# A change to a kernel

A Trainium2 kernel in raw Bass for eight cores. Each change is traced through the code before it is run; then its result is given, and at the end why.

## The inputs

From the reference program:

~~~python
D_MODEL = 1024
BATCH = 16
SEQ = 2048
DEPTH = 1
DEC_BATCH = 8
DEC_SEQ = 32
PAST_LEN = 1024
CHUNK = 64
PLE_DIM = 256
EPS = 1e-6
NEG_INF = -1e30
N_HEADS_A = 16
HEAD_DIM_A = 64
ATT_WIDTH = N_HEADS_A * HEAD_DIM_A
LEFT_CHUNKS = 8
ATT_PAST = LEFT_CHUNKS * CHUNK
BAND = ATT_PAST + CHUNK
REL_CLIP = 128
SSM_EXPAND = 2
D_INNER = SSM_EXPAND * D_MODEL
SSM_HEAD_DIM = 64
N_HEADS_S = D_INNER // SSM_HEAD_DIM
N_GROUPS = 4
HEADS_PER_GROUP = N_HEADS_S // N_GROUPS
D_STATE = 128
SSM_CONV = 4
CONV_DIM = D_INNER + 2 * N_GROUPS * D_STATE
D_FF = 3 * D_MODEL
FFN_CONV = 3
IN_SIZES = (ATT_WIDTH, ATT_WIDTH, ATT_WIDTH, D_INNER, CONV_DIM, N_HEADS_S, 2 * D_MODEL)
N_IN = 3 * ATT_WIDTH + D_INNER + CONV_DIM + N_HEADS_S + 2 * D_MODEL
def setup_inputs(seed: int = 0) -> dict:
    key = jax.random.key(seed)
    ks = jax.random.split(key, 40)
    f32 = jnp.float32
    def nrm(k, shape, s):
        return s * jax.random.normal(k, shape, f32)
    l_att = min(ATT_PAST, PAST_LEN)
    dt0 = jnp.exp(jax.random.uniform(ks[20], (DEPTH, N_HEADS_S), f32, math.log(1e-3), math.log(1e-1)))
    dt_bias = dt0 + jnp.log(-jnp.expm1(-dt0))
    a_log = jnp.log(jax.random.uniform(ks[21], (DEPTH, N_HEADS_S), f32, 1.0, 16.0))
    return {
        'x_prompt': nrm(ks[0], (BATCH, SEQ, D_MODEL), 1.0),
        'x_sample': nrm(ks[1], (DEC_BATCH, DEC_SEQ, D_MODEL), 1.0),
        'cache_k': nrm(ks[2], (DEPTH, DEC_BATCH, l_att, N_HEADS_A, HEAD_DIM_A), 1.0),
        'cache_v': nrm(ks[3], (DEPTH, DEC_BATCH, l_att, N_HEADS_A, HEAD_DIM_A), 1.0),
        'state_ssm': nrm(ks[4], (DEPTH, DEC_BATCH, N_HEADS_S, SSM_HEAD_DIM, D_STATE), 0.1),
        'state_conv_ssm': nrm(ks[5], (DEPTH, DEC_BATCH, SSM_CONV - 1, CONV_DIM), 1.0),
        'state_conv_ffn': nrm(ks[6], (DEPTH, DEC_BATCH, FFN_CONV - 1, 2 * D_FF), 1.0),
        'p_prompt': nrm(ks[7], (DEPTH, BATCH, SEQ, PLE_DIM), 1.0),
        'p_sample': nrm(ks[8], (DEPTH, DEC_BATCH, DEC_SEQ, PLE_DIM), 1.0),
        'g_mix': 1.0 + nrm(ks[9], (DEPTH, D_MODEL), 0.05),
        'w_in': nrm(ks[10], (DEPTH, D_MODEL, N_IN), D_MODEL ** -0.5),
        'b_gate': nrm(ks[11], (DEPTH, 2 * D_MODEL), 0.01),
        'g_q': 1.0 + nrm(ks[12], (DEPTH, HEAD_DIM_A), 0.05),
        'g_k': 1.0 + nrm(ks[13], (DEPTH, HEAD_DIM_A), 0.05),
        'rel_bias': nrm(ks[14], (DEPTH, N_HEADS_A, 2 * REL_CLIP + 1), 0.1),
        'conv_ssm_w': nrm(ks[15], (DEPTH, SSM_CONV, CONV_DIM), SSM_CONV ** -0.5),
        'conv_ssm_b': nrm(ks[16], (DEPTH, CONV_DIM), 0.01),
        'dt_bias': dt_bias,
        'a_log': a_log,
        'd_skip': 1.0 + nrm(ks[17], (DEPTH, N_HEADS_S), 0.1),
        'g_ssm': 1.0 + nrm(ks[18], (DEPTH, D_INNER), 0.05),
        'w_proj_a': nrm(ks[19], (DEPTH, ATT_WIDTH, D_MODEL), ATT_WIDTH ** -0.5),
        'w_proj_b': nrm(ks[22], (DEPTH, D_INNER, D_MODEL), D_INNER ** -0.5),
        'w_out': nrm(ks[23], (DEPTH, D_MODEL, D_MODEL), D_MODEL ** -0.5),
        'g_ffn': 1.0 + nrm(ks[24], (DEPTH, D_MODEL), 0.05),
        'w_up': nrm(ks[25], (DEPTH, D_MODEL, 2 * D_FF), D_MODEL ** -0.5),
        'ffn_conv_w': nrm(ks[26], (DEPTH, FFN_CONV, 2 * D_FF), FFN_CONV ** -0.5),
        'ffn_conv_b': nrm(ks[27], (DEPTH, 2 * D_FF), 0.01),
        'w_down': nrm(ks[28], (DEPTH, D_FF, D_MODEL), D_FF ** -0.5),
        'g_ple': 1.0 + nrm(ks[29], (DEPTH, D_MODEL), 0.05),
        'w_ple_gate': nrm(ks[30], (DEPTH, D_MODEL, D_MODEL), D_MODEL ** -0.5),
        'w_ple': nrm(ks[31], (DEPTH, PLE_DIM, D_MODEL), PLE_DIM ** -0.5),
    }
~~~

## The kernel

This version passes the check below. Parts that the changes do not touch are left out, as marked.

~~~python
import numpy as np
from contextlib import ExitStack
import concourse.bass as bass
import concourse.mybir as mybir
from concourse.bass_utils import run_bass_kernel_spmd
F32 = mybir.dt.float32
BF16 = mybir.dt.bfloat16
AF = mybir.ActivationFunctionType
ALU = mybir.AluOpType
AX = mybir.AxisListType
EPS = 1e-6
D = 1024
# ... lines 13 to 24 left out
    def at(self, t, u=0, back=0):
        return self.handle, self.step * max(0, t * self.per + u + 1 - back)
    def inc(self, t, u=0):
        assert self.count == t * self.per + u, (self.handle, self.count, t, u)
        self.count += 1
        return self.handle, self.step
# ... lines 31 to 33 left out
        self.sample = kind == 's'
        self.bs = 32 if self.sample else 128
        self.nb = 1 if self.sample else 4
        self.ncol = self.bs * self.nb
        self.first = self.sample or ti == 0
        self.last = self.sample or ti == NT - 1
        self.t0 = 0 if self.sample else ti * 512
        self.cur = 0 if self.sample else ti % 2
# ... lines 42 to 65 left out
def build(SEQ, NSEQ=2, SAMPLE=True):
    NT = SEQ // 512
# ... lines 68 to 73 left out
    xp = din("xp", [NSEQ, SEQ, D])
    ppT = din("ppT", [NSEQ, 256, SEQ])
    xsm = din("xsm", [32, D])
# ... lines 77 to 108 left out
    W_V, W_Q, W_DT, W_X, W_Z = 0, 2, 6, (7, 8, 10, 11, 13, 15), (9, 12, 14, 16)
    Z_AFTER = (6, 7, 9, 10, 13, 14, 16, 17, 18, 19, 21, 22, 23, 23, 23, 23)
    W_G = len(plan)
    plan += [[(w_in, 0, 8, 8224 + 512 * i, 512)] for i in range(4)]
    W_PA = len(plan)
    plan += [[(w_pa, 0, 8, 512 * i, 512)] for i in range(2)]
    W_PB = len(plan)
# ... lines 116 to 118 left out
    W_U = len(plan)
    plan += [[(w_up, 0, 8, 256 * i, 256), (w_up, 0, 8, 3072 + 256 * i, 256)] for i in range(12)]
    W_D = len(plan)
# ... lines 122 to 136 left out
    tiles = [Tile(s * NT + ti, 'p', s, ti, NT) for s in range(NSEQ) for ti in range(NT)]
    if SAMPLE:
        tiles.append(Tile(len(tiles), 's', 0, 0, NT))
    for i, T in enumerate([T for T in tiles if T.last]):
        T.e = i
    NTILES = len(tiles)
    n = 0
    for T in tiles:
        T.ub = n
        n += 8 * T.nu
    stg_base, n = [], 0
    for T in tiles:
# ... lines 149 to 151 left out
    with ExitStack() as st:
        def sb(name, shape, dt):
            return st.enter_context(nc.sbuf_tensor(name, list(shape), dt))
        def sig(name, per, step=1):
            return Sig(st.enter_context(nc.semaphore(name)), per, step)
        xt = sb("xt", [128, 4, D], F32)
        hTw = sb("hTw", [128, 8, 516], BF16)
        hT = hTw[:, :, 4:516]
        past = sb("past", [128, 8, 8], BF16)
        R3 = sb("R3", [128, 8192], BF16)
# ... lines 162 to 165 left out
        R1 = sb("R1", [128, 24, 512], BF16)
        SCR = sb("SCR", [128, 5120], F32)
        hst = sb("hst", [128, 2048], F32)
        hbf = sb("hbf", [128, 2048], BF16)
        Et = sb("Et", [128, 16, 256], BF16)
        wsl = [sb("wsl%d" % i, [128, 4096], BF16) for i in range(NSLOT)]
        xhalo = sb("xhalo", [128, 24, 3], F32)
        uhalo = sb("uhalo", [128, 48, 2], F32)
        cst = sb("cst_sb", [128, NCST], F32)
        mk = sb("mk_sb", [128, 6, 128], BF16)
# ... lines 176 to 182 stand in the diff
        rec = sb("rec", [128, 8], F32)
        PS = st.enter_context(nc.psum_tensor("PS", [128, 4096], F32))
        def bank(i):
            return PS[:, i * 512:(i + 1) * 512]
# ... lines 187 to 199 left out
        ya_tm = [R3[:, 7168 + i * 512: 7168 + (i + 1) * 512].rearrange("p (b h d) -> p b h d", b=4, h=2) for i in range(2)]
        vbh = [v[:, :, :].rearrange("p b (h c) -> p b h c", c=66) for v in vb]
# ... lines 202 to 205 left out
            return PS[:, i * 512:(i + 2) * 512].rearrange("p (h c) -> p h c", h=2)[:, :, 0:260].rearrange("p h (b c) -> p h b c", c=65)
        def yt2(m):
# ... lines 208 to 214 stand in the diff
        xnb = [scr_b(2048, 1024), scr_b(18432, 1024)]
        junk = scr_b(0, 1024)
# ... lines 217 to 251 left out
        l_cst, l_mk, l_id, l_bx = (sig(n, 1, 16) for n in ("l_cst", "l_mk", "l_id", "l_bx"))
        l_hst, l_ck = (sig(n, 1, 16) for n in ("l_hst", "l_ck"))
        l_cv = sig("l_cv", 4, 16)
# ... lines 255 to 267 stand in the diff
        p_v, a_v, d_vst = (sig(n, 8) for n in ("p_v", "a_v", "d_vst"))
        p_z, a_z = sig("p_z", 16), sig("a_z", 16)
        p_x, a_xc, d_xt, a_xs = sig("p_x", 24), sig("a_xc", 24), sig("d_xt", 72), sig("a_xs", 24)
        p_dt, d_dt = sig("p_dt", 1), sig("d_dt", 1)
        p_sc, a_ex, d_pt, p_pv = (sig(n, 1) for n in ("p_sc", "a_ex", "d_pt", "p_pv"))
        d_rec, d_nm, p_yt, d_ya = (sig(n, 8) for n in ("d_rec", "d_nm", "p_yt", "d_ya"))
        a_dt, d_ac, p_cum, a_cum, d_spl, d_w2 = sig("a_dt", 3), sig("d_ac", 4), sig("p_cum", 2), sig("a_cum", 1), sig("d_spl", 10), sig("d_w2", 1)
# ... lines 275 to 283 left out
        p_d, p_dk, d_d = sig("p_d", 8), sig("p_dk", 4), sig("d_d", 8)
        p_p, a_p, d_p = sig("p_p", 8), sig("a_p", 8), sig("d_p", 16)
        p_end, a_end, o_end = sig("p_end", 6), sig("a_end", 6), sig("o_end", 6, 16)
        def w_loads(i):
            return sum(len(plan[k]) if k < NPLAN else 1 for k in range(i % NSLOT, i + 1, NSLOT))
        def last_use(t, j):
# ... lines 290 to 310 left out
            if j < W_P:
                half, kg = divmod(j - W_D, 3)
                return p_d.at(t, (half + 1) * T.nb - 1) if kg == 2 else p_dk.at(t, 2 * half + kg)
            return p_p.at(t, T.nb - 1 if j == W_P else 2 * T.nb - 1)
        def pe_program(pe):
# ... lines 316 to 321 left out
            def mm_tm(out, slot, src, b, bs, nk=8, ncols=512, koff=0, start=True, stop=True):
                ins = None
                for kc in range(nk):
                    ins = pe.matmul(out, lhsT=src[:, koff + kc, b * 128: b * 128 + bs], rhs=slot[:, kc, 0:ncols],
                                    start=(start and kc == 0), stop=(stop and kc == nk - 1))
                return ins
# ... lines 328 to 331 left out
            def rms_T(T, w, b):
                u = T.nb * w + b
                pe.wait_ge(*d_xn.at(T.t, u))
                pe.wait_ge(*d_hT.at(T.t, u, back=2))
                ins = None
                for kc in range(8):
                    ins = pe.transpose(out=bankb(6 + b % 2)[:, kc * 128: kc * 128 + T.bs], in_=xnb[b % 2][0:T.bs, kc * 128:(kc + 1) * 128],
                                       identity=identb[0:T.bs, 0:T.bs])
                ins.then_inc(*p_xT.inc(T.t, u))
            def qk_norm(T, c):
                t, ncol = T.t, T.ncol
                pe.wait_ge(*a_qsq.at(t, c))
                pe.wait_ge(*a_qln.at(t, c, back=2))
                pe.matmul(bank(2 + 5 * (c % 2))[:, 0:ncol], lhsT=blk1, rhs=sqb[c % 2][:, 0:ncol], start=True, stop=True).then_inc(*p_qn.inc(t, c))
                if c >= 8 and T.last:
                    pe.wait_ge(*d_knf.at(T.e, c - 8))
                    pe.wait_ge(*a_kst.at(T.e, c - 8, back=1))
                    ins = None
                    for b in range(T.nb):
                        ins = pe.transpose(out=bank(4)[0:T.bs, b * 128:(b + 1) * 128], in_=knf[:, T.cols(b)], identity=identf[:, :])
# ... lines 352 to 364 stand in the diff
                        pe.wait_ge(*d_hT.at(T.t, b))
                    if u >= 2:
                        pe.wait_ge(*a_v.at(T.t, u - 2))
                        if T.last:
# ... lines 369 to 384 stand in the diff
                    if c >= 1:
                        qk_norm(T, c - 1)
                qk_norm(T, 15)
            def z_unit(T, u):
                blk, b = divmod(u, T.nb)
                slot = weights(T, W_Z[blk])
                if u >= 2:
                    pe.wait_ge(*a_z.at(T.t, u - 2))
                mm_tm(bank(6 + u % 2)[0:T.bs, :], slot, hT, b, T.bs).then_inc(*p_z.inc(T.t, u))
            def dt_proj(T):
                slot, ins = weights(T, W_DT), None
# ... lines 396 to 398 left out
            def conv_half(T, pair, slot, c, width, half):
                t0, ins = 5 - width + 256 * half, None
# ... lines 401 to 411 left out
            def x_proj(T):
# ... lines 413 to 419 left out
                for c in range(24):
                    slot = weights(T, W_X[c // 4])
# ... lines 422 to 444 left out
            def values(T, j):
                nq, hp, p, first = T.bs, j // T.nu, pT[j % 3], j % T.nu == 0
# ... lines 447 to 612 left out
            def merge(T):
                t, ncol, bs, nb = T.t, T.ncol, T.bs, T.nb
                for c in range(16):
                    if c % 4 == 0:
                        slot = weights(T, W_G + c // 4)
# ... lines 618 to 621 left out
                for c in range(8):
                    if c % 4 == 0:
                        slot = weights(T, W_PA + c // 4)
# ... lines 625 to 630 left out
                for c in range(8):
                    if c % 2 == 0:
                        slot = weights(T, W_PB + c // 2).rearrange("p k (h n) -> p (k h) n", h=2)
# ... lines 634 to 640 left out
                for u in range(2 * nb):
                    b, half = divmod(u, 2)
# ... lines 643 to 649 left out
            def ffn(T):
# ... lines 651 to 657 left out
                for c in range(24):
                    if c % 2 == 0:
                        slot = weights(T, W_U + c // 2).rearrange("p k (h n) -> p (k h) n", h=2)
# ... lines 661 to 664 left out
                    for k in range(2):
# ... lines 666 to 671 left out
                        else:
                            if u >= 4:
                                conv_half(T, u % 4, slot[:, 8 * k:8 * k + 8, :], c % 2, 3, 0)
                            conv_half(T, u % 4, slot[:, 8 * k:8 * k + 8, :], c % 2, 3, 1).then_inc(*p_u.inc(t, u))
                for half in range(2):
                    for kg in range(3):
                        slot = weights(T, W_D + 3 * half + kg)
                        pe.wait_ge(*d_gu.at(t, 8 * kg + 7))
                        for b in range(nb):
                            if half == 1 and kg == 0:
                                pe.wait_ge(*d_d.at(t, b))
                            elif kg == 0 and b % 2 == 0:
                                pe.wait_ge(*d_ut.at(t, 2 * (44 + b // 2) + 1))
                            ins = mm_tm(bank(b)[0:bs, :], slot, R1, b, bs, koff=8 * kg, start=(kg == 0), stop=(kg == 2))
                            if kg == 2:
# ... lines 687 to 693 stand in the diff
                for u in range(2 * nb):
                    half, b = divmod(u, nb)
                    if b == 0:
                        slotg = weights(T, W_P + 2 * half)
                    if u == 0:
                        slotp = weights(T, W_P + 1)[:, 0:4, :].rearrange("p (k h) n -> p h k n", h=2)
                    if half == 0:
                        if b + 1 < nb:
                            rms_T(T, 2, b + 1)
                        pe.wait_ge(*d_hT.at(t, 2 * nb + b))
                    bg = 2 * (b % 2)
                    if u >= 2:
                        pe.wait_ge(*d_p.at(t, 2 * (u - 2)))
                    elif u == 1 and nb == 1:
# ... lines 708 to 713 stand in the diff
                for q in range(4):
                    ins = None
# ... lines 716 to 718 left out
                    ins.then_inc(*p_end.inc(e, q))
                pe.transpose(out=bank(4)[0:72, 0:128], in_=xhalo[:, :, :].rearrange("p c r -> p (c r)"), identity=identf[:, :]).then_inc(*p_end.inc(e, 4))
# ... lines 721 to 726 stand in the diff
                dt_proj(T)
                x_proj(T)
                attention(T)
# ... lines 730 to 754 stand in the diff
                act.activation(out=sqb[c % 2][:, 0:ncol], in_=bank((0, 1, 5, 6)[c % 4])[:, 0:ncol], func=AF.Square).then_inc(*a_qsq.inc(t, c))
            def qk_B(T, c):
                t, ncol, i = T.t, T.ncol, c % 2
                act.wait_ge(*p_qn.at(t, c))
                act.wait_ge(*d_qk.at(t, c, back=2))
                act.activation(out=rs[i][:, 0:ncol], in_=bank(2 + 5 * i)[:, 0:ncol], func=AF.Ln, scale=1.0 / 64, bias=EPS).then_inc(*a_qln.inc(t, c))
                act.wait_ge(*a_qln.at(t, c))
                act.activation(out=rs[i][:, 0:ncol], in_=rs[i][:, 0:ncol], func=AF.Exp, scale=-0.5).then_inc(*a_qrs.inc(t, c))
                if c >= 8 and T.last:
# ... lines 764 to 767 left out
                    act.activation(out=stg[0:T.bs, n % 2, 0:T.nb * 128], in_=bank(4)[0:T.bs, 0:T.nb * 128], func=AF.Copy).then_inc(*a_kst.inc(T.e, c - 8))
            def v_evac(T):
# ... lines 770 to 783 stand in the diff
                t = T.t
                for c in range(24):
                    act.wait_ge(*p_x.at(t, c))
                    act.wait_ge(*a_xs.at(t, c, back=3))
                    act.activation(out=cv_out(T, cacc[c % 3]), in_=cv_in(T, c % 3, 0), func=AF.Identity, scale=C('cw', c * 4), bias=C('cb', c)).then_inc(*a_xc.inc(t, c))
# ... lines 789 to 857 left out
            def ssd_norm(T, b):
                t, nt = T.t, T.bs
                sc = ssb[0:nt, 8 + 4 * (b % 2):12 + 4 * (b % 2)]
# ... lines 861 to 908 left out
            def ffn(T):
                t = T.t
                for c in range(24):
                    for k in range(2):
# ... lines 913 to 916 left out
                        act.activation(out=cv_out(T, cac[k][c % 3]), in_=cv_in(T, u % 4, 0), func=AF.Identity, scale=C('fw', ch * 3), bias=C('fb', ch)).then_inc(*a_uc.inc(t, u))
                    if c >= 1:
                        gelu(T, c - 1)
# ... lines 920 to 926 stand in the diff
                    if u >= 2:
                        act.wait_ge(*d_p.at(T.t, 2 * (u - 2) + 1))
# ... lines 929 to 934 stand in the diff
                    w, rows = (512, 128) if q < 4 else (128, 72 if q == 4 else 96)
                    act.wait_ge(*p_end.at(e, q))
                    act.activation(out=est[0:rows, q * 512:q * 512 + w], in_=bank(q)[0:rows, 0:w], func=AF.Copy).then_inc(*a_end.inc(e, q))
            act.wait_ge(*d_const.at(0, 0))
# ... lines 939 to 950 stand in the diff
                    if c >= 1:
# ... lines 952 to 954 left out
                attention(T)
# ... lines 956 to 977 stand in the diff
                if w < 2 and b == 3:
                    dve.wait_ge(*d_hT.at(t, u))
                    dve.wait_ge(*d_past.at(t, 2 * w))
                    dve.tensor_copy(out=past[:, :, 4 * w:4 * w + 3 - w], in_=hTw[:, :, 513 + w:516]).then_inc(*d_past.inc(t, 2 * w + 1))
            def qk(T, c):
                t, ncol, i = T.t, T.ncol, c % 2
# ... lines 984 to 989 stand in the diff
                    dve.scalar_tensor_tensor(out=knf[:, 0:ncol], in0=src, scalar=g, in1=rs[i][:, 0:ncol], op0=ALU.mult, op1=ALU.mult).then_inc(*d_knf.inc(T.e, c - 8))
                dve.scalar_tensor_tensor(out=dst, in0=src, scalar=g, in1=rs[i][:, 0:ncol], op0=ALU.mult, op1=ALU.mult).then_inc(*d_qk.inc(t, c))
            def v_out(T):
                for u in range(2 * T.nb):
                    n = stg_base[T.e] + u
                    dve.wait_ge(*a_v.at(T.t, u))
                    if n >= 2:
                        dve.wait_ge(*o_st[n % 2].at(n // 2 - 1))
                    dve.tensor_copy(out=stg[0:T.bs, n % 2, :], in_=bank(u % 2)[0:T.bs, :]).then_inc(*d_vst.inc(T.e, u))
            def x_conv(T):
                t, n = T.t, 32 if T.sample else 256
                if T.sample:
                    dve.wait_ge(*a_end.at(T.e - 1, 5))
# ... lines 1003 to 1005 left out
                for c in range(24):
                    dve.wait_ge(*a_xc.at(t, c))
                    if T.last:
                        dve.tensor_copy(out=xhalo[:, c, :], in_=cv2(c % 3)[:, 0 if T.sample else 1, n:n + 3])
                    for k in range(3):
                        if k:
                            dve.wait_ge(*d_xt.at(t, 3 * c + k - 1))
                        dve.scalar_tensor_tensor(out=cv_out(T, cacc[c % 3]), in0=cv_in(T, c % 3, k + 1), scalar=C('cw', c * 4 + k + 1),
                                                 in1=cv_out(T, cacc[c % 3]), op0=ALU.mult, op1=ALU.add).then_inc(*d_xt.inc(t, 3 * c + k))
            def att_p(T, j):
# ... lines 1016 to 1018 left out
                for (c, w, e0, nk) in T.units[j % T.nu][1]:
                    pv = p[0:nk, :, c:c + w]
                    ins = dve.tensor_tensor(out=pv, in0=pv, in1=Et[0:nk, 2 * hp:2 * hp + 2, e0:e0 + w], op=ALU.mult)
# ... lines 1022 to 1048 left out
            def dt_sums(T):
                t, nt, nb, n = T.t, T.bs, T.nb, 32 * T.nb
                cs, ln = bank(7)[0:n, 0:nt], bank(7)[0:n, 128:128 + nt]
                a0, a1, a2, b0, b1, b2 = (v[0:n, 0:nt] for v in t3)
# ... lines 1053 to 1144 left out
            def merge(T):
                t, ncol, bs, nb = T.t, T.ncol, T.bs, T.nb
                for c in range(8):
                    dve.wait_ge(*p_pa.at(t, c))
                    dve.tensor_tensor(out=t1[:, c, 0:ncol], in0=bank(c % 2)[:, 0:ncol], in1=R1[:, c, 0:ncol], op=ALU.mult).then_inc(*d_pa.inc(t, c))
                for c in range(8):
# ... lines 1151 to 1153 left out
                    dve.tensor_tensor(out=tmpB[c % 2][:, 0:ncol], in0=bank(c % 2)[:, 0:ncol], in1=R1[:, 8 + c, 0:ncol], op=ALU.mult).then_inc(*d_pb.inc(t, 2 * c))
                    dve.wait_ge(*d_pb.at(t, 2 * c))
                    dve.tensor_tensor(out=mT[:, c, 0:ncol], in0=t1[:, c, 0:ncol], in1=tmpB[c % 2][:, 0:ncol], op=ALU.add).then_inc(*d_pb.inc(t, 2 * c + 1))
# ... lines 1157 to 1162 stand in the diff
                        rms_A(T, 1, b - 1)
                    if half == 1 and b >= 2:
                        rms_B(T, 1, b - 2)
                if nb > 1:
                    rms_B(T, 1, nb - 2)
                rms_A(T, 1, nb - 1)
                rms_B(T, 1, nb - 1)
            def geglu(T, c):
                dve.wait_ge(*a_gl.at(T.t, c))
                dve.tensor_tensor(out=R1[:, c, 0:T.ncol], in0=gl[c % 2][:, 0:T.ncol], in1=cac[1][c % 3][:, 0:T.ncol], op=ALU.mult).then_inc(*d_gu.inc(T.t, c))
            def ffn(T):
                t, bs, nb, n = T.t, T.bs, T.nb, 32 if T.sample else 256
                for c in range(24):
                    for k in range(2):
# ... lines 1177 to 1180 left out
                        for tap in range(1, 3):
                            if tap == 2:
                                dve.wait_ge(*d_ut.at(t, 2 * u))
                            dve.scalar_tensor_tensor(out=acc, in0=cv_in(T, u % 4, tap), scalar=C('fw', ch * 3 + tap),
                                                     in1=acc, op0=ALU.mult, op1=ALU.add).then_inc(*d_ut.inc(t, 2 * u + tap - 1))
# ... lines 1186 to 1188 left out
                for u in range(2 * nb):
                    half, b = divmod(u, nb)
                    dve.wait_ge(*p_d.at(t, u))
                    xs = xt[0:bs, b, half * 512:(half + 1) * 512]
                    dve.tensor_tensor(out=xs, in0=xs, in1=bank(b)[0:bs, :], op=ALU.add).then_inc(*d_d.inc(t, u))
                    if half == 1:
                        if b >= 2:
                            rms_B(T, 2, b - 2)
# ... lines 1197 to 1203 stand in the diff
                    i = b % 2
                    dve.wait_ge(*a_p.at(t, u))
                    dve.tensor_tensor(out=sgt[i][0:bs, :], in0=sgt[i][0:bs, :], in1=bank(2 * i + 1)[0:bs, :], op=ALU.mult).then_inc(*d_p.inc(t, 2 * u))
# ... lines 1207 to 1212 stand in the diff
            dve.wait_ge(*a_const.at(0, 0))
            dve.memset(Et[64:128, :, 0:64], 0.0).then_inc(*d_const.inc(0, 1))
            dve.wait_ge(*a_const.at(0, 1))
            dve.tensor_scalar(out=aneg, in0=aneg, scalar1=-1.0, scalar2=None, op0=ALU.mult).then_inc(*d_const.inc(0, 2))
            for i in range(2):
                dve.memset(vbh[i][:, :, :, 64:65], 1.0).then_inc(*d_const.inc(0, 3 + i))
            dve.wait_ge(*l_mk.at(0))
# ... lines 1220 to 1237 stand in the diff
                    qk(T, c)
                x_conv(T)
                attention(T)
# ... lines 1241 to 1247 stand in the diff
                while issued[0] < min(T.t * NPLAN + upto, NTILES * NPLAN):
                    i = issued[0]
# ... lines 1250 to 1285 left out
            for T in tiles:
# ... lines 1287 to 1300 left out
                else:
                    pool.dma_start(out=pet[:], in_=ppT[T.s, :, T.t0:T.t0 + 512].rearrange("(c p) t -> p c t", p=128)).then_inc(*l_pe.inc(T.t))
                load_weights(T, W_G + NSLOT + 2)
                pool.wait_ge(*d_yb.at(T.t, 4 * T.nb - 1))
                pool.memset(vbh[1 - T.cur][:, :, :, 64:65], 1.0).then_inc(*g_one.inc(T.t))
                load_weights(T, NPLAN)
        def sp_program(sp):
            def x_load(T, b):
                if T.sample:
                    if b == 0:
# ... lines 1311 to 1316 stand in the diff
                    sp.wait_ge(l_w[s].handle, 16 * w_loads(j))
                    sp.dma_start(out=wscr[j, :, 0:block_len(j)], in_=wsl[s][:, 0:block_len(j)]).then_inc(*o_w[s].inc(j // NSLOT))
            def seg_rows(T):
                t, nt, nb = T.t, T.bs, T.nb
                n = 32 * nb
                sp.wait_ge(*p_seg.at(t, 0, back=1))
                sp.wait_ge(*d_spl.at(t, 9))
                sp.dma_start(out=sscr[0:n, :, 0:nt], in_=scr_b(2048, 768)[0:n, :].rearrange("p (k i) -> p k i", k=6)[:, :, 0:nt]).then_inc(*o_seg.inc(t))
                sp.wait_ge(*o_seg.at(t))
# ... lines 1326 to 1331 left out
            def kv_store(T):
                bs, nb = T.bs, T.nb
                k_dst, v_dst = (ksm, vsm) if T.sample else (kp[T.s], vp[T.s])
                for u in range(2 * nb):
                    n = stg_base[T.e] + u
                    blk, b = divmod(u, nb)
                    sp.wait_ge(*d_vst.at(T.e, u))
                    sp.dma_start(out=v_dst[b * 128:b * 128 + bs, blk * 512:(blk + 1) * 512], in_=stg[0:bs, n % 2, :]).then_inc(*o_st[n % 2].inc(n // 2))
                for hp in range(8):
                    n = stg_base[T.e] + 2 * nb + hp
# ... lines 1342 to 1348 stand in the diff
                    return
# ... lines 1350 to 1358 stand in the diff
                    sp.wait_ge(*a_end.at(T.e, q))
                    if q < 4:
                        dst, src = sd[q * 512:(q + 1) * 512, :].rearrange("(j p) n -> p j n", p=128), est[:, q * 512:(q + 1) * 512].rearrange("p (j n) -> p j n", j=4)
                    elif q == 4:
                        dst, src = cd.rearrange("r (c f) -> c r f", f=128), est[0:72, 2048:2176]
                    else:
                        dst, src = fd.rearrange("r (c f) -> c r f", f=128), est[0:96, 2560:2688]
                    sp.dma_start(out=dst, in_=src).then_inc(*o_end.inc(T.e, q))
# ... lines 1367 to 1372 stand in the diff
                if T.sample:
                    sp.wait_ge(*a_end.at(T.e - 1, 5))
                    sp.dma_start(out=hst[:], in_=st_ssmT).then_inc(*l_hst.inc(0))
                    for b in range(1, 4):
                        sp.wait_ge(*o_y[b].at(T.t - 1))
                    for i in range(3):
                        sp.dma_start(out=xt[32 * i:32 * i + 3, 1, :], in_=st_conv[:, 1024 * i:1024 * (i + 1)]).then_inc(*l_xh.inc(0, i))
                        sp.dma_start(out=xt[32 * i:32 * i + 2, 2:4, :], in_=st_ffn[:, 2048 * i:2048 * (i + 1)].rearrange("p (a c) -> p a c", a=2)).then_inc(*l_uh.inc(0, i))
                if T.t == 0:
                    spill(0, W_DT)
                if T.last:
                    kv_store(T)
                if T.t == 0:
                    spill(W_DT, W_G)
# ... lines 1387 to 1393 stand in the diff
                sp.wait_ge(*o_st[i].at(o_st[i].count - 1))
            sp.wait_ge(*o_end.at(0, o_end.count - 1))
            for b in range(4):
                sp.wait_ge(*o_y[b].at(o_y[b].count - 1))
# ... lines 1398 to 1489 left out
def kernel(**inputs):
    SEQ = int(np.asarray(inputs['x_prompt']).shape[1])
    n_cores = int(np.asarray(inputs['x_prompt']).shape[0]) // 2
    return _run(inputs, SEQ, n_cores)
~~~

## The check

Each version is built for the chip and then run in the instruction-level simulator with its race detector on. The run must end, and the outputs must be finite and agree with the reference within bounds. A version can fail by a data race, a semaphore race, a deadlock, NaN or inf, wrong values, a read of memory that it has not written, or a refusal by the build. The simulator fills memory that was never written with NaN and refuses most reads of bytes that still belong to an earlier tile.

## Change 1, to the kernel above

~~~diff
--- before.py
+++ after.py
@@ -176,7 +176,7 @@
         identf = sb("identf", [128, 128], F32)
         stg = sb("stg", [128, 2, 512], F32)
         dtr = sb("dtr", [128, 4, 32], F32)
-        ssb = sb("ssb", [128, 16], F32)
+        ssb = sb("ssb", [128, 28], F32)
         segR = sb("segR", [128, 4096], BF16)
         segL = sb("segL", [128, 1024], BF16)
         dskT = sb("dskT", [128, 16, 128], BF16)
@@ -208,7 +208,8 @@
             i = 4 + 2 * (m % 2)
             return PS[:, i * 512:(i + 2) * 512].bitcast(BF16).rearrange("p (h c) -> p h c", h=2)[:, :, 528:784]
         zs = R2[:, :].rearrange("p (b c) -> p b c", b=4)
-        est = R1[:, :, :].rearrange("p c t -> p (c t)").bitcast(F32)
+        est = R3[:, :].bitcast(F32)
+        xr = R1[:, :, :].rearrange("p c t -> p (c t)").bitcast(F32)[:, 0:4096].rearrange("p (b c) -> p b c", b=4)
         t1 = R2[:, :].bitcast(F32).rearrange("p (c t) -> p c t", c=8)
         tmpE = R2[:, :].bitcast(F32).rearrange("p (h t) -> p h t", h=16)
         mT = yaT
@@ -255,13 +256,16 @@
         l_w = [sig("l_w%d" % i, 1, 16) for i in range(NSLOT)]
         o_w = [sig("o_w%d" % i, 1, 16) for i in range(NSLOT)]
         l_x = [sig("l_x%d" % i, 1, 16) for i in range(4)]
+        l_xr = [sig("l_xr%d" % i, 1, 16) for i in range(4)]
         o_y = [sig("o_y%d" % i, 1, 16) for i in range(4)]
         l_pe = sig("l_pe", 1, 16)
         o_st = [sig("o_st%d" % i, 1, 16) for i in range(2)]
         l_xh, l_uh = sig("l_xh", 3, 16), sig("l_uh", 3, 16)
         d_const, a_const = sig("d_const", 6), sig("a_const", 2)
-        d_init, a_init = sig("d_init", 3), sig("a_init", 1)
-        a_sq, a_rln, a_rms, d_xn, p_xT, d_hT = (sig(n, 12) for n in ("a_sq", "a_rln", "a_rms", "d_xn", "p_xT", "d_hT"))
+        d_init, d_p0, a_init = sig("d_init", 2), sig("d_p0", 1), sig("a_init", 1)
+        a_sq0, a_ln0, a_rms0 = sig("a_sq0", 4), sig("a_ln0", 1), sig("a_rms0", 1)
+        a_sq, a_rln, a_rms = (sig(n, 8) for n in ("a_sq", "a_rln", "a_rms"))
+        d_xn, p_xT, d_hT = (sig(n, 12) for n in ("d_xn", "p_xT", "d_hT"))
         d_past = sig("d_past", 4)
         p_qk, a_qsq, p_qn, a_qln, a_qrs, d_qk = (sig(n, 16) for n in ("p_qk", "a_qsq", "p_qn", "a_qln", "a_qrs", "d_qk"))
         d_knf, p_kt, a_kst = (sig(n, 8) for n in ("d_knf", "p_kt", "a_kst"))
@@ -352,13 +356,10 @@
                     ins.then_inc(*p_kt.inc(T.e, c - 8))
             def v_proj(T):
                 nb = T.nb
-                rms_T(T, 0, 0)
                 if T.t > 0 and tiles[T.t - 1].last:
                     pe.wait_ge(*a_end.at(tiles[T.t - 1].e, 5))
                 for u in range(2 * nb):
                     blk, b = divmod(u, nb)
-                    if blk == 0 and b + 1 < nb:
-                        rms_T(T, 0, b + 1)
                     if b == 0:
                         slot = weights(T, W_V + blk)
                     if blk == 0:
@@ -369,16 +370,18 @@
                             pe.wait_ge(*d_vst.at(T.e, u - 2))
                     elif u == 1 and nb == 1:
                         pe.wait_ge(*a_v.at(T.t, 0))
-                    mm_tm(bank(u % 2)[0:T.bs, :], slot, hT, b, T.bs).then_inc(*p_v.inc(T.t, u))
+                    mm_tm(bank(4 + u % 2)[0:T.bs, :], slot, hT, b, T.bs).then_inc(*p_v.inc(T.t, u))
             def qk(T):
                 t, ncol = T.t, T.ncol
                 for c in range(16):
                     if c % 4 == 0:
                         slot = weights(T, W_Q + c // 4)
-                    if c < 2:
-                        pe.wait_ge(*a_v.at(t, 2 * T.nb - 2 + c))
+                    if c == 0 and t > 0:
+                        pe.wait_ge(*d_p.at(t - 1, 15))
+                    elif c == 2:
+                        pe.wait_ge(*a_v.at(t, 2 * T.nb - 1))
                         if T.last:
-                            pe.wait_ge(*d_vst.at(T.e, 2 * T.nb - 2 + c))
+                            pe.wait_ge(*d_vst.at(T.e, 2 * T.nb - 1))
                     elif c >= 4:
                         pe.wait_ge(*d_qk.at(t, c - 4))
                     mm_fm(bank((0, 1, 5, 6)[c % 4])[:, 0:ncol], slot, c % 4, hT, ncol).then_inc(*p_qk.inc(t, c))
@@ -687,7 +690,7 @@
                                 ins.then_inc(*p_d.inc(t, half * nb + b))
                             elif b == nb - 1:
                                 ins.then_inc(*p_dk.inc(t, 2 * half + kg))
-            def ple(T):
+            def ple(T, N):
                 t, bs, nb = T.t, T.bs, T.nb
                 rms_T(T, 2, 0)
                 pe.wait_ge(*l_pe.at(t))
@@ -708,6 +711,8 @@
                         pe.wait_ge(*d_p.at(t, 0))
                     mm_tm(bank(bg)[0:bs, :], slotg, hT, b, bs)
                     mm_tm(bank(bg + 1)[0:bs, :], slotp[:, half], pet, b, bs, nk=2).then_inc(*p_p.inc(t, u))
+                    if half == 1 and N is not None and b < N.nb:
+                        rms_T(N, 0, b)
             def states_out(T):
                 e = T.e
                 pe.wait_ge(*d_p.at(T.t, 4 * T.nb - 1))
@@ -721,6 +726,8 @@
                 pe.transpose(out=bank(5)[0:96, 0:128], in_=uhalo[:, :, :].rearrange("p c r -> p (c r)"), identity=identf[:, :]).then_inc(*p_end.inc(e, 5))
             pe.wait_ge(*l_mk.at(0))
             pe.wait_ge(*l_id.at(0))
+            for b in range(4):
+                rms_T(tiles[0], 0, b)
             for T in tiles:
                 v_proj(T)
                 qk(T)
@@ -730,25 +737,35 @@
                 ssd(T)
                 merge(T)
                 ffn(T)
-                ple(T)
+                ple(T, tiles[T.t + 1] if T.t + 1 < NTILES else None)
                 if T.last:
                     states_out(T)
         def act_program(act):
             def rms_A(T, w, b):
-                t, u, bs = T.t, T.nb * w + b, T.bs
+                t, u, bs = T.t, T.nb * (w - 1) + b, T.bs
                 sc = ssb[:, 4 * (b % 2):4 * (b % 2) + 4]
-                if w == 0:
-                    act.wait_ge(*l_x[b].at(t))
-                elif w == 1:
+                if w == 1:
                     act.wait_ge(*d_o.at(t, 2 * b + 1))
                 else:
                     act.wait_ge(*d_d.at(t, T.nb + b))
-                act.wait_ge(*d_xn.at(t, u, back=2))
+                if u >= 2:
+                    act.wait_ge(*d_xn.at(t, T.nb * w + b - 2))
                 act.activation(out=junk[0:bs, :], in_=xt[0:bs, b, :], func=AF.Square, accum_out=sc[0:bs, 0:1]).then_inc(*a_sq.inc(t, u))
                 act.wait_ge(*a_sq.at(t, u))
                 act.activation(out=sc[0:bs, 1:2], in_=sc[0:bs, 0:1], func=AF.Ln, scale=1.0 / D, bias=EPS).then_inc(*a_rln.inc(t, u))
                 act.wait_ge(*a_rln.at(t, u))
                 act.activation(out=sc[0:bs, 2:3], in_=sc[0:bs, 1:2], func=AF.Exp, scale=-0.5).then_inc(*a_rms.inc(t, u))
+            def rms_sq(T, b):
+                act.wait_ge(*l_xr[b].at(T.t))
+                if b > 0:
+                    act.wait_ge(*a_sq0.at(T.t, b - 1))
+                act.activation(out=junk[0:T.bs, :], in_=xr[0:T.bs, b, :], func=AF.Square, accum_out=ssb[0:T.bs, 16 + b:17 + b]).then_inc(*a_sq0.inc(T.t, b))
+            def rms_rs(T):
+                bs, nb = T.bs, T.nb
+                act.wait_ge(*a_sq0.at(T.t, nb - 1))
+                act.activation(out=ssb[0:bs, 20:20 + nb], in_=ssb[0:bs, 16:16 + nb], func=AF.Ln, scale=1.0 / D, bias=EPS).then_inc(*a_ln0.inc(T.t))
+                act.wait_ge(*a_ln0.at(T.t))
+                act.activation(out=ssb[0:bs, 24:24 + nb], in_=ssb[0:bs, 20:20 + nb], func=AF.Exp, scale=-0.5).then_inc(*a_rms0.inc(T.t))
             def qk_A(T, c):
                 t, ncol = T.t, T.ncol
                 act.wait_ge(*p_qk.at(t, c))
@@ -770,14 +787,12 @@
                 for u in range(2 * T.nb):
                     blk, b = divmod(u, T.nb)
                     act.wait_ge(*p_v.at(T.t, u))
-                    act.activation(out=vbh[T.cur][0:T.bs, b, 8 * blk:8 * blk + 8, 0:64], in_=bank(u % 2)[0:T.bs, :].rearrange("p (h d) -> p h d", d=64), func=AF.Copy).then_inc(*a_v.inc(T.t, u))
+                    act.activation(out=vbh[T.cur][0:T.bs, b, 8 * blk:8 * blk + 8, 0:64], in_=bank(4 + u % 2)[0:T.bs, :].rearrange("p (h d) -> p h d", d=64), func=AF.Copy).then_inc(*a_v.inc(T.t, u))
             def z_evac(T, u):
                 blk, b = divmod(u, T.nb)
                 act.wait_ge(*p_z.at(T.t, u))
                 act.activation(out=zs[0:T.bs, b, blk * 512:(blk + 1) * 512], in_=bank(6 + u % 2)[0:T.bs, :], func=AF.Silu).then_inc(*a_z.inc(T.t, u))
             def x_silu(T, c):
-                if c == 0 and T.t > 0 and tiles[T.t - 1].last:
-                    act.wait_ge(*o_end.at(tiles[T.t - 1].e, 5))
                 act.wait_ge(*d_xt.at(T.t, 3 * c + 2))
                 act.activation(out=R1[:, c, 0:T.ncol], in_=cacc[c % 3][:, 0:T.ncol], func=AF.Silu).then_inc(*a_xs.inc(T.t, c))
             def x_conv(T):
@@ -920,7 +935,7 @@
                 gelu(T, 23)
                 for b in range(T.nb):
                     rms_A(T, 2, b)
-            def ple(T):
+            def ple(T, N):
                 for u in range(2 * T.nb):
                     b, i = u % T.nb, (u % T.nb) % 2
                     act.wait_ge(*p_p.at(T.t, u))
@@ -929,6 +944,11 @@
                     elif u == 1 and T.nb == 1:
                         act.wait_ge(*d_p.at(T.t, 1))
                     act.activation(out=sgt[i][0:T.bs, :], in_=bank(2 * i)[0:T.bs, :], func=AF.Sigmoid).then_inc(*a_p.inc(T.t, u))
+                    if N is not None:
+                        if u < N.nb:
+                            rms_sq(N, u)
+                        if u == 3:
+                            rms_rs(N)
             def states_out(T):
                 e = T.e
                 for q in range(6):
@@ -939,12 +959,13 @@
             act.activation(out=Et[:], in_=tmpE, func=AF.Exp).then_inc(*a_const.inc(0, 0))
             act.wait_ge(*l_cst.at(0))
             act.activation(out=aneg, in_=aneg, func=AF.Exp).then_inc(*a_const.inc(0, 1))
+            for b in range(4):
+                rms_sq(tiles[0], b)
+            rms_rs(tiles[0])
             for T in tiles:
                 if T.sample:
                     act.wait_ge(*l_hst.at(0))
                     act.activation(out=hbf[:], in_=hst[:], func=AF.Copy).then_inc(*a_init.inc(0))
-                for b in range(T.nb):
-                    rms_A(T, 0, b)
                 v_evac(T)
                 for c in range(16):
                     qk_A(T, c)
@@ -956,22 +977,28 @@
                 ssd(T)
                 merge(T)
                 ffn(T)
-                ple(T)
+                ple(T, tiles[T.t + 1] if T.t + 1 < NTILES else None)
                 if T.last:
                     states_out(T)
         def dve_program(dve):
             def rms_A(T, w, b):
                 t, u, bs = T.t, T.nb * w + b, T.bs
-                sc = ssb[:, 4 * (b % 2):4 * (b % 2) + 4]
-                dve.wait_ge(*a_rms.at(t, u))
                 dve.wait_ge(*p_xT.at(t, u, back=2))
-                dve.tensor_scalar(out=xnb[b % 2][0:bs, :], in0=xt[0:bs, b, :], scalar1=sc[0:bs, 2:3], scalar2=None, op0=ALU.mult).then_inc(*d_xn.inc(t, u))
+                if w == 0:
+                    dve.wait_ge(*a_rms0.at(t))
+                    dve.tensor_scalar(out=xnb[b % 2][0:bs, :], in0=xr[0:bs, b, :], scalar1=ssb[0:bs, 24 + b:25 + b], scalar2=None, op0=ALU.mult).then_inc(*d_xn.inc(t, u))
+                else:
+                    sc = ssb[:, 4 * (b % 2):4 * (b % 2) + 4]
+                    dve.wait_ge(*a_rms.at(t, u - T.nb))
+                    dve.tensor_scalar(out=xnb[b % 2][0:bs, :], in0=xt[0:bs, b, :], scalar1=sc[0:bs, 2:3], scalar2=None, op0=ALU.mult).then_inc(*d_xn.inc(t, u))
             def rms_B(T, w, b):
                 t, u, bs = T.t, T.nb * w + b, T.bs
                 dve.wait_ge(*p_xT.at(t, u))
                 old = (slice(1, 4), slice(2, 4))
                 if w < 2 and b == 0 and not T.sample:
                     dve.wait_ge(*d_past.at(t, 2 * w, back=1))
+                    if w == 0 and T.first:
+                        dve.wait_ge(*d_p0.at(T.s))
                     dve.tensor_copy(out=hTw[:, :, old[w]], in_=past[:, :, 4 * w:4 * w + 3 - w]).then_inc(*d_past.inc(t, 2 * w))
                 dve.tensor_tensor(out=hT[:, :, b * 128: b * 128 + bs], in0=bankb(6 + b % 2).rearrange("p (k t) -> p k t", k=8)[:, :, 0:bs],
                                   in1=C(('gmix', 'gffn', 'gple')[w], 0, 8).unsqueeze(2).to_broadcast([128, 8, bs]), op=ALU.mult).then_inc(*d_hT.inc(t, u))
@@ -984,6 +1011,8 @@
                 src, g = bank((0, 1, 5, 6)[c % 4])[:, 0:ncol], C('gk' if c >= 8 else 'gq')
                 dst = qT[:, c, 0:ncol] if c < 8 else kTb[T.cur][:, c - 8, 0:ncol]
                 dve.wait_ge(*a_qrs.at(t, c))
+                if c == 0 and t > 0 and tiles[t - 1].last:
+                    dve.wait_ge(*o_end.at(tiles[t - 1].e, 5))
                 if c >= 8 and T.last:
                     if c > 8:
                         dve.wait_ge(*p_kt.at(T.e, c - 9))
@@ -1157,6 +1186,8 @@
                 for u in range(2 * nb):
                     b, half = divmod(u, 2)
                     dve.wait_ge(*p_o.at(t, u))
+                    if half == 0:
+                        dve.wait_ge(*l_x[b].at(t))
                     xs = xt[0:bs, b, half * 512:(half + 1) * 512]
                     dve.tensor_tensor(out=xs, in0=xs, in1=bank(u % 2)[0:bs, :], op=ALU.add).then_inc(*d_o.inc(t, u))
                     if half == 0 and b >= 1:
@@ -1197,7 +1228,7 @@
                         rms_A(T, 2, b)
                 for b in range(max(0, nb - 2), nb):
                     rms_B(T, 2, b)
-            def ple(T):
+            def ple(T, N):
                 t, bs, nb = T.t, T.bs, T.nb
                 for u in range(2 * nb):
                     half, b = divmod(u, nb)
@@ -1207,6 +1238,18 @@
                     dve.wait_ge(*d_p.at(t, 2 * u))
                     xs = xt[0:bs, b, half * 512:(half + 1) * 512]
                     dve.tensor_tensor(out=xs, in0=xs, in1=sgt[i][0:bs, :], op=ALU.add).then_inc(*d_p.inc(t, 2 * u + 1))
+                    if N is not None:
+                        if u == 3:
+                            first_norm(N, 0)
+                        if half == 1 and b < N.nb:
+                            rms_B(N, 0, b)
+                            if b + 2 < N.nb:
+                                rms_A(N, 0, b + 2)
+            def first_norm(T, b0):
+                if T.first and not T.sample:
+                    dve.memset(past[:], 0.0).then_inc(*d_p0.inc(T.s))
+                for b in range(b0, min(2, T.nb)):
+                    rms_A(T, 0, b)
             dve.wait_ge(*l_cst.at(0))
             dve.wait_ge(*l_bx.at(0))
             dve.tensor_tensor(out=tmpE, in0=tmpE, in1=C('ch', 0, 16).unsqueeze(2).to_broadcast([128, 16, 256]), op=ALU.subtract).then_inc(*d_const.inc(0, 0))
@@ -1220,18 +1263,17 @@
             dve.tensor_tensor(out=dskT[:], in0=identb.unsqueeze(1).to_broadcast([128, 16, 128]), in1=C('dskip', 0, 16).unsqueeze(2).to_broadcast([128, 16, 128]),
                               op=ALU.mult).then_inc(*d_const.inc(0, 5))
             dve.wait_ge(*d_const.at(0, 2))
+            first_norm(tiles[0], 0)
+            for b in range(4):
+                rms_B(tiles[0], 0, b)
+                if b < 2:
+                    rms_A(tiles[0], 0, b + 2)
             for T in tiles:
                 if T.first and not T.sample:
                     if T.s > 0:
                         dve.wait_ge(*a_end.at(T.s - 1, 5))
                     dve.memset(hst[:], 0.0).then_inc(*d_init.inc(T.s, 0))
                     dve.memset(hbf[:], 0.0).then_inc(*d_init.inc(T.s, 1))
-                    dve.memset(past[:], 0.0).then_inc(*d_init.inc(T.s, 2))
-                for b in range(T.nb):
-                    rms_A(T, 0, b)
-                    if b >= 1:
-                        rms_B(T, 0, b - 1)
-                rms_B(T, 0, T.nb - 1)
                 if T.last:
                     v_out(T)
                 for c in range(16):
@@ -1241,7 +1283,7 @@
                 ssd(T)
                 merge(T)
                 ffn(T)
-                ple(T)
+                ple(T, tiles[T.t + 1] if T.t + 1 < NTILES else None)
         def pool_program(pool):
             issued = [0]
             def load_weights(T, upto):
@@ -1311,6 +1353,11 @@
                         sp.dma_start(out=xt[0:32, 0, :], in_=xsm).then_inc(*l_x[0].inc(T.t))
                 else:
                     sp.dma_start(out=xt[:, b, :], in_=xp[T.s, T.t0 + b * 128: T.t0 + (b + 1) * 128, :]).then_inc(*l_x[b].inc(T.t))
+            def xr_load(T, b):
+                if T.sample:
+                    sp.dma_start(out=xr[0:32, 0, :], in_=xsm).then_inc(*l_xr[0].inc(T.t))
+                else:
+                    sp.dma_start(out=xr[:, b, :], in_=xp[T.s, T.t0 + b * 128: T.t0 + (b + 1) * 128, :]).then_inc(*l_xr[b].inc(T.t))
             def spill(j0, j1):
                 for j in range(j0, j1):
                     s = j % NSLOT
@@ -1342,7 +1389,11 @@
                     sp.wait_ge(*a_kst.at(T.e, hp))
                     sp.dma_start(out=k_dst[:, hp * 128:(hp + 1) * 128].rearrange("(b p) d -> p b d", p=bs),
                                  in_=stg[0:bs, n % 2, 0:nb * 128].rearrange("p (b d) -> p b d", b=nb)).then_inc(*o_st[n % 2].inc(n // 2))
-            def y_store(T):
+            def y_store(T, N):
+                if N is not None:
+                    sp.wait_ge(*p_d.at(T.t, 7))
+                    for b in range(N.nb):
+                        xr_load(N, b)
                 if T.sample:
                     sp.wait_ge(*d_p.at(T.t, 3))
                     sp.dma_start(out=ysm, in_=xt[0:32, 0, :]).then_inc(*o_y[0].inc(T.t))
@@ -1350,9 +1401,10 @@
                 for b in range(4):
                     sp.wait_ge(*d_p.at(T.t, 2 * (4 + b) + 1))
                     sp.dma_start(out=yp[T.s, T.t0 + b * 128: T.t0 + (b + 1) * 128, :], in_=xt[:, b, :]).then_inc(*o_y[b].inc(T.t))
-                    if T.t + 1 < NTILES and (b == 0 or not tiles[T.t + 1].sample):
+                if N is not None:
+                    for b in range(N.nb):
                         sp.wait_ge(*o_y[b].at(T.t))
-                        x_load(tiles[T.t + 1], b)
+                        x_load(N, b)
             def states_store(T):
                 sd, cd, fd = (ssms[0], cssms[0], cffns[0]) if T.sample else (ssmp[T.s], cssmp[T.s], cffnp[T.s])
                 for q in range(6):
@@ -1367,6 +1419,8 @@
             sp.dma_start(out=cst[:], in_=cst_d).then_inc(*l_cst.inc(0))
             sp.dma_start(out=identf[:], in_=mk_d[:, 0:128]).then_inc(*l_id.inc(0))
             sp.dma_start(out=tmpE.rearrange("p h t -> p (h t)"), in_=biasx).then_inc(*l_bx.inc(0))
+            for b in range(4):
+                xr_load(tiles[0], b)
             for b in range(4):
                 x_load(tiles[0], b)
             for T in tiles:
@@ -1387,7 +1441,7 @@
                 seg_rows(T)
                 if T.t == 0:
                     spill(W_G, NPLAN)
-                y_store(T)
+                y_store(T, tiles[T.t + 1] if T.t + 1 < NTILES else None)
                 if T.last:
                     states_store(T)
             for i in range(2):
~~~

### Trace

1. Hunks in order.
 - `ssb` grows from 16 to 28 columns.
 - `est` moves from `R1` to `R3`; `xr` is a new float32 view of `R1`.
 - New semaphores `l_xr`, `d_p0`, `a_sq0`, `a_ln0`, `a_rms0`; `d_init` drops to 2, and `a_sq`, `a_rln`, `a_rms` drop to 8.
 - PE `v_proj`: loses its `rms_T` calls and now writes `bank(4 + u % 2)`.
 - PE `qk`: the waits for c < 2 are replaced by `d_p` at c = 0 and `a_v`/`d_vst` at c = 2.
 - PE `ple`: calls `rms_T(N, 0, b)` in its second half; startup runs four `rms_T`.
 - ACT: `rms_A` only for w = 1 and 2, new `rms_sq` and `rms_rs`, `v_evac` reads banks 4 and 5, and `x_silu` loses its `o_end` wait.
 - DVE: `rms_A` w = 0 reads `xr`, `past` is cleared in `first_norm`, `qk` waits `o_end`, `merge` waits `l_x`, `ple` runs the next tile's norm.
 - SP: `xr_load`, and `y_store` takes N.

2. Space. `ssb` grows by 48 bytes per partition; `xr` and `est` are views. `est` reaches column 2816 of float32, so 11264 of the 16384 bytes of `R3`. `xr` takes 4096 float32, or 16 KiB, inside the 24 KiB of `R1`. Both fit.

3. Is `R1` free when `xr_load(N, b)` writes it? `y_store` first waits `p_d.at(T.t, 7)`, the increment of the last down-projection unit. PE reads `R1` as `lhsT` up to that matmul, and matmuls complete in program order by the Trainium skill's TensorE page. The `geglu` writes precede those reads through `d_gu`. On the other side, `x_silu` next writes `R1` after the `d_xt` chain, which follows this tile's qk. Those matmuls need `hT`, whose chain passes through the `xr` reads. This closes.

4. New statistics. ACT at u = 0..3 of `ple` runs `rms_sq(N, u)` and after u = 3 runs `rms_rs(N)`, filling `ssb` columns 16..19, 20..23 and 24..27. DVE reads column 24 + b after `a_rms0.at(t)`. For the sample tile nb = 1, only b = 0 is written and read. Counts: four `a_sq0` per prompt tile, and the sample tile comes last, so the assertion in `inc` holds. `a_sq` uses u = nb·(w-1)+b, and DVE waits `a_rms.at(t, u - T.nb)`, the same number. These agree.

5. Can `ple` deadlock? DVE at u = 3 calls `first_norm(N, 0)`, needing ACT's `rms_rs`, which needs only `l_xr` and its own queue. PE at u = 4 issues its gate matmuls, then `rms_T(N, 0, 0)`, needing `d_xn` from DVE's u = 3. DVE at u = 4 then needs `p_p` of unit 4, already issued, and `p_xT`. At b = 2, `rms_T` needs the `d_xn` that DVE produces after u = 4. No cycle appears. SP's `y_store` loads `xr` before waiting for any `d_p`, so the loads do not depend on DVE's progress.

6. Is `hT` overwritten early? `rms_B(N, 0, b)` writes block b after `p_xT`, and that transpose follows unit 4 + b's gate matmul on PE, the last reader of block b. For b = 0 `back=2` in `rms_T` gives 12t-1, the previous tile's unit 10, the last earlier user of bank 6. `xnb[0]` is guarded the same way by `p_xT`. Closed.

7. `past`: `first_norm` clears it and increments `d_p0`; `rms_B` at b = 0 of a first prompt tile waits `d_p0.at(T.s)`. The removed `d_init` index 2 was for this memset. No printed line waits on that index.

8. `est` in `R3`: DVE's first `qk` of the next tile waits `o_end.at(..., 5)` before writing. The full aliasing of `R3` stands in left-out lines, so it cannot be settled beyond that.

9. V now goes to banks 4 and 5. Who reads it? `v_evac` reads `bank(4 + u % 2)`, as changed. `v_out` on DVE, called `if T.last`, is printed outside every hunk and so remains:
 `dve.wait_ge(*a_v.at(T.t, u))`
 `dve.tensor_copy(out=stg[0:T.bs, n % 2, :], in_=bank(u % 2)[0:T.bs, :])`
 It still reads banks 0 and 1, while `mm_tm(bank(4 + u % 2)...)` leaves the values in banks 4 and 5. `kv_store` then sends `stg` to `vp` and `vsm`. For a last prompt tile at t > 0, banks 0 and 1 hold leftover data from the previous tile's gate and embedding products.

10. Are those reads ordered with PE's next writes to banks 0 and 1? For a last prompt tile, nb = 4 and u runs 0..7. The last `v_proj` unit, u = 7, waits `d_vst.at(T.e, 5)`. PE then enters `qk`: at c = 0 it waits for `weights` and `d_p.at(t - 1, 15)`, the previous tile's last update, and issues matmuls into `bank(0)`. At c = 1 it has no bank wait and writes `bank(1)`. The wait `d_vst.at(T.e, 2 * T.nb - 1)` appears only at c = 2. DVE's copies for u = 6 (bank 0) and u = 7 (bank 1) wait only for `a_v` of 6 and 7.

11. Does another wait close this? `qk_norm(T, 0)` comes after c = 1's matmuls. PE's waits before c = 0 cover `d_vst` up to unit 5, never 6 or 7. DVE's copies wait on ACT and on the store semaphore `o_st`, not on PE's qk. Nothing orders PE's write of bank 0 against DVE's read for u = 6, in either direction. The old code closed exactly this with `d_vst.at(T.e, 2 * T.nb - 2 + c)` at c < 2. The sample tile has the same hole: u = 0 and u = 1 read banks 0 and 1, with no `d_vst` wait before c = 2.

12. Severity. The Trainium skill's PSUM page states that a TensorE write and a VectorE read of one bank and quadrant at once raise a collision error, with no arbitration. Here DVE can only start u = 6 after ACT evacuates unit 6, while PE goes on from unit 7 into c = 0, so the two are likely to be close in time. `stg` also has two slots whose DMAs delay `v_out` further.

13. Forecast. The V outputs are certain to be wrong, but that would be judged at the end of the run. The unordered PE write and DVE read of banks 0 and 1 on a last tile occurs during it, and the race detector should meet it first.

Verdict before the run: it fails with a data race (chance of passing: 3 in 100).

### Result

The version failed with a data race.

~~~text
PsumBankConflict: PSUM bank conflict (core 0): DVE READ(PS) and the earlier PE WRITE(PS) both use PSUM bank 0, partitions 0-31, and nothing orders them: the earlier instruction is PE instruction #9689 and engine DVE is only synchronized with PE instructions through #9673.
Prior Instruction I-11425 :  PE Matmult out=[dt.float32@PS_set:[[4096, 128], [1, 512]]] in=[dt.bfloat16@hTw_set+3616:[[4128, 128], [1, 512]], dt.bfloat16@wsl2_set+3584:[[4096, 128], [1, 128]]] start_tensor_calc=False stop_tensor_calc=True tile_size=(128, 128) tile_position=(0, 0)  update:S[p_qk]++1
Current Instruction I-43398 : DVE TensorCopy out=[dt.float32@stg_set:[[1024, 128], [1, 512]]] in=[dt.float32@PS_set:[[4096, 128], [1, 512]]]  update:S[d_vst]++1
~~~

## Trying a fix

Steps 9 to 11 found this. The prior PE Matmult updating `p_qk` is #9689, writing `bank(0)`; the current DVE TensorCopy updating `d_vst` is `v_out`, synchronized only through #9673. A repair must make `v_out` read `bank(4 + u % 2)`; restoring waits would leave the wrong values.

~~~diff
--- before.py
+++ after.py
@@ -1025,5 +1025,5 @@
                     if n >= 2:
                         dve.wait_ge(*o_st[n % 2].at(n // 2 - 1))
-                    dve.tensor_copy(out=stg[0:T.bs, n % 2, :], in_=bank(u % 2)[0:T.bs, :]).then_inc(*d_vst.inc(T.e, u))
+                    dve.tensor_copy(out=stg[0:T.bs, n % 2, :], in_=bank(4 + u % 2)[0:T.bs, :]).then_inc(*d_vst.inc(T.e, u))
             def x_conv(T):
                 t, n = T.t, 32 if T.sample else 256
~~~

DVE now reads the banks that hold V, after `a_v`. PE rewrites them after `d_vst` of u - 2, and `qk` reaches bank 5 only at c = 2, after the last `d_vst`; bank 4 follows at c = 8. No count or space changes. The remaining risk is a second fault hidden by the first: the layouts of `R3` and `SCR`, with `sqb`, `sgt` and `junk`, rest on left-out lines. A pass is likelier than not. Chance of passing: 75 in 100.

The patched version passed the check.

The pass confirms that reading `bank(4 + u % 2)` in `v_out` removes the conflict and gives V outputs within bounds; the patched version was not run on a chip. This cures the fault: it adds no wait and gives up no part of the change. The forecast's doubt about `R3` and `SCR` rested on left-out lines; the check found no fault there. The printed code shows no other reader of V left to mend.

## Why change 1 failed

A quadrant of a PSUM bank may be rewritten by another engine only once the last read there is known to have finished, by the reader's signal or by something ordered after that read, and every reader must follow a product that moves. The first half is the PSUM page's rule of semaphore-guarding a bank; the second follows from the dataflow. Before the change, `d_vst.at(T.e, 2 * T.nb - 2 + c)` at c < 2 protected the copies.

A chip would be harmed: V outputs come from the wrong banks, and, where the read and the write meet in time, the PSUM page says that the collision raises an error and that the reader mostly gets wrong data (not run).

The trace in hindsight. The forecast was right. Steps 9 to 11 decided it.

Step 6 can look doubtful in "the previous tile's unit 10, the last earlier user of bank 6". `d_hT.at(t, 0, back=2)` asks for 12t - 1 increments, which end with unit 10 of a prompt tile. Bank 6 is also written by `z_unit`, by `qk` at c = 3, 7, 11 and 15, and in `attention`, `ssd` and `ffn`, but all of these come earlier than unit 10, so the claim stands.

Step 5 is too broad in "the loads do not depend on DVE's progress": `y_store` first waits `p_d.at(T.t, 7)`, and the second half of the down projection waits `d_d.at(t, b)` from DVE. The loads depend on DVE's `ffn` but not on its `ple`, so no cycle follows.

Step 2 is false in its figures for `est`: the last slice is `est[0:96, 2560:2688]`, so `est` reaches column 2688, or 10752 bytes, not 2816 and 11264. It still fits. Step 10 is false in "wait only for `a_v` of 6 and 7": `v_out` also waits for `o_st` when n >= 2, as step 11 says. That wait does not order the copies against PE, so the conclusion is unchanged.

Step 8 rested on left-out lines about `R3`. The patched version keeps that hunk and passes, which settles the doubt for this check.

To carry over. When a PSUM result moves to other banks, list every engine that reads the old banks, including readers under `if T.last`, before accepting a wait that was moved later because the old banks were thought free.
